# A change to a kernel

A Trainium2 kernel in raw Bass. Each change is traced through the code before it is run; then its result is given, and at the end why.

## The inputs

From the reference program:

~~~python
D_MODEL = 1024
BATCH = 1
SEQ = 1024
DEPTH = 1
GRID_W = 64
CTX_LEN = 256
D_SSD = D_MODEL
SSD_HEADDIM = 64
SSD_HEADS = D_SSD // SSD_HEADDIM
SSD_GROUPS = 4
SSD_HEADS_PER_GROUP = SSD_HEADS // SSD_GROUPS
SSD_STATE = 128
CONV_W = 5
CHUNK = 128
CONV_DIM = D_SSD + 2 * SSD_GROUPS * SSD_STATE
D_FOURIER = D_MODEL // 2
FOURIER_GROUPS = 4
FOURIER_CH = D_FOURIER // FOURIER_GROUPS
D_MIX = D_SSD + D_FOURIER
D_PROJ = D_SSD + CONV_DIM + 2 * SSD_HEADS + D_FOURIER
N_EXPERT_GROUPS = 4
EXPERTS_PER_GROUP = 8
N_EXPERTS = N_EXPERT_GROUPS * EXPERTS_PER_GROUP
TOP_K_INNER = 2
D_EXPERT = D_MODEL // 2
EXPERT_BLOCK = 128
EPS = 1e-6
SSM_WIDTH = D_MODEL // 2
SSM_GROUP_CH = 16
SSM_GROUPS = SSM_WIDTH // SSM_GROUP_CH
SSM_STATE = 64
SGU_WIDTH = D_MODEL // 2
SGU_HEADS = 8
SGU_HEAD_DIM = SGU_WIDTH // SGU_HEADS
SGU_CHUNK = 128
IN_WIDTH = SSM_WIDTH + 2 * SGU_WIDTH
N_GROUPS = 4
N_EXPERTS_2 = N_GROUPS * EXPERTS_PER_GROUP
TOP_K = 2
D_FF_EXPERT = D_MODEL // 2
def setup_inputs(seed=0):
    out = dict(first_inputs(seed))
    for name, value in second_inputs(seed + 1).items():
        if name != "x":
            out[name + "_2"] = value
    return out
def setup_inputs(seed=0):
    import zlib
    import numpy as np
    out = dict(_drawn_inputs(seed))
    spreads = {}
    factors = {}
    for name, (base, spread) in spreads.items():
        noise = np.random.default_rng([zlib.crc32(name.encode()), seed]).standard_normal(out[name].shape)
        drawn = base * np.exp(spread * noise) if base else spread * noise
        out[name] = jnp.asarray(drawn.astype(out[name].dtype))
    for name, factor in factors.items():
        out[name] = (out[name] * factor).astype(out[name].dtype)
    return out
~~~

## The kernel

This version passes the check below. Parts that the changes do not touch are left out, as marked.

~~~python
import math
from contextlib import ExitStack
import concourse.bass as bass
from concourse import mybir
P = 128
D = 1024
SEQ = 1024
T = SEQ // P
J = D // P
N_EXPERTS = 32
# ... lines 11 to 21 stand in the diff
I32 = mybir.dt.int32
U32 = mybir.dt.uint32
ALU = mybir.AluOpType
ACT = mybir.ActivationFunctionType
AX = mybir.AxisListType
def bc(ap, n, axis):
    wide = ap.unsqueeze(axis)
# ... lines 29 to 31 left out
def moe_phase(nc, tag, x_in, mod, norm_w, w_rg, b_rg, w_re, b_re, w_gate, w_up, w_down, yrows, pool_dma, keep):
    xr_dram = nc.dram_tensor(f"{tag}_xr", (SEQ, D), F32, kind="Internal").ap()
    blk_dram = nc.dram_tensor(f"{tag}_blk", (1, 4 * NPAIR), I32, kind="Internal").ap()
    x_t = x_in.rearrange("(t p) d -> t p d", p=P)
    xr_t = xr_dram.rearrange("(t p) d -> t p d", p=P)
    NE, NG = w_gate.shape[0], w_re.shape[0]
# ... lines 38 to 44 stand in the diff
            return ctx.enter_context(nc.sbuf_tensor(f"{tag}_{name}", shape, dt))
        def sem(name):
# ... lines 47 to 49 left out
        X, ident = kept("X", [P, T, D]), kept("ident", [P, P])
        gate1, gate2, ss, rstd = (kept(n, [P, T]) for n in ("gate1", "gate2", "ss", "rstd"))
        pos1, pos2 = kept("pos1", [P, T], I32), kept("pos2", [P, T], I32)
        NB = NPAIR + 2
# ... lines 54 to 66 stand in the diff
            return (gb_dram, ub_dram)[p // 2][e][p % 2] if p < 4 else db_dram[e][p - 4]
        with ExitStack() as c2:
            def sb2(name, shape, dt=F32):
                return c2.enter_context(nc.sbuf_tensor(f"{tag}_{name}", shape, dt))
# ... lines 71 to 86 left out
            iota_p = sb2("iota_p", [P, 1])
            tokf = sb2("tokf", [P, T])
            iota_s = sb2("iota_s", [P, NHI])
# ... lines 90 to 111 left out
            nbig, nsml = sb2("nbig", [P, NE]), sb2("nsml", [P, NE])
            thr = sb2("thr", [P, NE])
            onese = sb2("onese", [P, NE])
            bend, send = sb2("bend", [P, NE]), sb2("send", [P, NE])
            bst, sst = sb2("bst", [P, NE]), sb2("sst", [P, NE])
            sbase, bbase = sb2("sbase", [P, NE]), sb2("bbase", [P, NE])
            half, npair, over, gain = (sb2(n, [P, 1]) for n in ("half", "npair", "over", "gain"))
# ... lines 119 to 122 left out
            early = sb2("early", [P, NE])
# ... lines 124 to 130 stand in the diff
            ps_l = ps2("ps_l", [P, T, 64])
            ps_q = ps2("ps_q", [P, 2, 512])
            ps_r, ps_c = (ps_q[:, 0, h * T * NE:(h + 1) * T * NE].rearrange("p (t e) -> p t e", e=NE) for h in range(2))
            ps_f = ps_q[:, 1, 0:2 * NB].rearrange("p (c i) -> p c i", c=2)
            ps_e = ps_q[:, 0, 0:NB]
# ... lines 136 to 156 left out
            s_ft, s_fi, s_step, s_zero, s_spread, s_we = (sem(k) for k in ("ft", "fi", "step", "zero", "spread", "we"))
            s_st = sem("st")
            s_sr = [sem(f"sr{r}") for r in range(RXS)]
            with nc.Block() as block:
# ... lines 161 to 182 left out
                def _(pool):
# ... lines 184 to 193 left out
                    nc.gpsimd.affine_select(out=SU[:, :], in_=ones[:, :], compare_op=ALU.is_gt, fill=0.0, base=0,
                                            pattern=[[1, P]], channel_multiplier=-1).then_inc(s_const, 1)
                    nc.gpsimd.affine_select(out=ident[:, :], in_=ones[:, :], compare_op=ALU.is_equal, fill=0.0,
                                            base=0, pattern=[[1, P]], channel_multiplier=-1).then_inc(s_const, 1)
# ... lines 198 to 209 stand in the diff
                        pool.wait_ge(s_sr[r], 16 * (T // RXS))
                    pool.wait_ge(s_zero, 3)
                    pool.wait_ge(s_fi, 2)
                    nc.gpsimd.indirect_dma_start(x_a[:, :], None, xr_dram,
                                                 bass.IndirectOffsetOnAxis(ap=idx_a[:, 0:1], axis=0),
                                                 bounds_check=SEQ - 1, oob_is_err=False).then_inc(s_xb[0], 16)
                    nc.gpsimd.indirect_dma_start(x_b[:, :], None, xr_half,
                                                 bass.IndirectOffsetOnAxis(ap=idx_b[:, 0:1], axis=0),
                                                 bounds_check=2 * SEQ - 1, oob_is_err=False).then_inc(s_xb[1], 16)
# ... lines 219 to 302 left out
                def _(v):
                    n = [0]
                    def link(ins):
                        n[0] += 1
                        ins.then_inc(s_d, 1)
                        v.wait_ge(s_d, n[0])
# ... lines 309 to 350 left out
                    v.sem_inc(s_step, 1)
# ... lines 352 to 386 left out
                    n_big, n_sml = bend[:, NE - 1:NE], send[:, NE - 1:NE]
                    v.sem_inc(s_step, 1)
                    link(nc.vector.tensor_tensor(half[:, :], n_big, n_sml, ALU.add))
                    link(nc.vector.tensor_scalar(half[:, :], half[:, :], 0.5, 0.25, ALU.mult, ALU.add))
# ... lines 391 to 397 stand in the diff
                    link(nc.vector.tensor_scalar(sbase[:, :], sbase[:, :], gain[:, 0:1], over[:, 0:1], ALU.mult, ALU.add))
                    link(nc.vector.scalar_tensor_tensor(out=sbase[:, :], in0=sst[:, :], scalar=float(PAIR), in1=sbase[:, :],
                                                        op0=ALU.mult, op1=ALU.add))
                    link(nc.vector.tensor_tensor(sbase[:, :], sbase[:, :], thr[:, :], ALU.subtract))
                    link(nc.vector.tensor_scalar(bbase[:, :], bst[:, :], float(PAIR), None, ALU.mult))
                    v.sem_inc(s_step, 1)
# ... lines 404 to 414 left out
                    for Mk, pos in ((M1, pos1), (M2, pos2)):
# ... lines 416 to 422 left out
                        link(nc.vector.scalar_tensor_tensor(out=pl[:, :], in0=ph[:, :], scalar=-float(SB), in1=posf[:, :],
                                                            op0=ALU.mult, op1=ALU.add))
                        link(nc.vector.tensor_tensor(ol[:, k, :, :], bc(iota_s[:, 0:SB], T, 1), bc(pl[:, :], SB, 2), ALU.is_equal))
# ... lines 426 to 432 stand in the diff
                    link(nc.vector.tensor_scalar(upper[:, :], iota_p[:, :], SB - 0.5, 2.0 * PAD, ALU.is_gt, ALU.add))
                    v.wait_ge(s_ft, 1)
# ... lines 435 to 460 stand in the diff
    xr_dram = nc.dram_tensor(f"{tag}_xr", (SEQ, D), F32, kind="Internal").ap()
    blk_dram = nc.dram_tensor(f"{tag}_blk", (1, 4 * NPAIR), I32, kind="Internal").ap()
    out_t = x_out.rearrange("(t p) d -> t p d", p=P)
    xr_t = xr_dram.rearrange("(t p) d -> t p d", p=P)
    NE, NG = w_gate.shape[0], w_re.shape[0]
# ... lines 466 to 472 stand in the diff
            return ctx.enter_context(nc.sbuf_tensor(f"{tag}_{name}", shape, dt))
        def sem(name):
            return ctx.enter_context(nc.semaphore(f"{tag}_{name}"))
        X = sb("X", [P, T, D])
        ident = sb("ident", [P, P])
        NB = NPAIR + 2
        NHI = NB * PAIR // SB
# ... lines 480 to 486 stand in the diff
        with ExitStack() as products_only:
            mixed, mixed_bytes = alloc(products_only, tag)
        x_a, x_b = sb("xa", [P, D]), sb("xb", [P, D // 2])
# ... lines 490 to 497 stand in the diff
            return (gb_dram, ub_dram)[p // 2][e][p % 2] if p < 4 else db_dram[e][p - 4]
        with ExitStack() as c2:
            size = [4 * (D + D // 2 + 12 * WF)]
            def sb2(name, shape, dt=F32):
                size[0] += 4 * math.prod(shape[1:])
                return c2.enter_context(nc.sbuf_tensor(f"{tag}_{name}", shape, dt))
# ... lines 504 to 510 left out
            nbig, nsml, thr, bend, send, bst, sst, sbase, bbase, early = (
                sb2(n, [P, NE]) for n in ("nbig", "nsml", "thr", "bend", "send", "bst", "sst", "sbase", "bbase", "early"))
# ... lines 513 to 519 stand in the diff
            xs = sb2("xs", [P, RXS, D])
            xT = sb2("xT", [P, J, P])
# ... lines 522 to 527 left out
            iota_e, iota_p = sb2("iota_e", [P, NE]), sb2("iota_p", [P, 1])
            tokf, iota_s = sb2("tokf", [P, T]), sb2("iota_s", [P, NHI])
# ... lines 530 to 545 left out
            s_pos, s_blk, s_ft, s_fi, s_step, s_st, s_zero = (sem(k) for k in ("pos", "blk", "ft", "fi", "step", "st", "zero"))
# ... lines 547 to 551 left out
            with nc.Block() as block:
# ... lines 553 to 579 left out
                def _(pool):
# ... lines 581 to 590 left out
                    nc.gpsimd.affine_select(out=SU[:, :], in_=ones[:, :], compare_op=ALU.is_gt, fill=0.0, base=0,
                                            pattern=[[1, P]], channel_multiplier=-1).then_inc(s_const, 1)
                    nc.gpsimd.affine_select(out=ident[:, :], in_=ones[:, :], compare_op=ALU.is_equal, fill=0.0,
                                            base=0, pattern=[[1, P]], channel_multiplier=-1).then_inc(s_const, 1)
# ... lines 595 to 606 stand in the diff
                        pool.wait_ge(s_sr[r], 16 * (T // RXS))
                    pool.wait_ge(s_zero, 3)
                    pool.wait_ge(s_fi, 2)
                    nc.gpsimd.indirect_dma_start(x_a[:, :], None, xr_dram,
                                                 bass.IndirectOffsetOnAxis(ap=idx_a[:, 0:1], axis=0),
                                                 bounds_check=SEQ - 1, oob_is_err=False).then_inc(s_xb[0], 16)
                    nc.gpsimd.indirect_dma_start(x_b[:, :], None, xr_half,
                                                 bass.IndirectOffsetOnAxis(ap=idx_b[:, 0:1], axis=0),
                                                 bounds_check=2 * SEQ - 1, oob_is_err=False).then_inc(s_xb[1], 16)
# ... lines 616 to 702 left out
                def _(v):
                    n = [0]
                    def link(ins):
                        n[0] += 1
                        ins.then_inc(s_d, 1)
                        v.wait_ge(s_d, n[0])
# ... lines 709 to 785 left out
                    n_big, n_sml = bend[:, NE - 1:NE], send[:, NE - 1:NE]
                    v.sem_inc(s_step, 1)
                    link(nc.vector.tensor_tensor(half[:, :], n_big, n_sml, ALU.add))
                    link(nc.vector.tensor_scalar(half[:, :], half[:, :], 0.5, 0.25, ALU.mult, ALU.add))
# ... lines 790 to 796 stand in the diff
                    link(nc.vector.tensor_scalar(sbase[:, :], sbase[:, :], gain[:, 0:1], over[:, 0:1], ALU.mult, ALU.add))
                    link(nc.vector.scalar_tensor_tensor(out=sbase[:, :], in0=sst[:, :], scalar=float(PAIR), in1=sbase[:, :],
# ... lines 799 to 801 left out
                    v.sem_inc(s_step, 1)
# ... lines 803 to 828 left out
                    link(nc.vector.tensor_reduce(sg[:, :], eg[:, :, :], AX.X, ALU.add))
                    link(nc.vector.scalar_tensor_tensor(out=den[:, :], in0=e2[:, :], scalar=1.0, in1=sg[:, :],
# ... lines 831 to 837 stand in the diff
                    link(nc.vector.tensor_scalar(upper[:, :], iota_p[:, :], SB - 0.5, 2.0 * PAD, ALU.is_gt, ALU.add))
                    v.wait_ge(s_ft, 1)
# ... lines 840 to 865 stand in the diff
    K, R = D // P, 4
    def alloc(to, tag):
        wh, wl = (to.enter_context(nc.sbuf_tensor(f"{tag}_{n}", [P, K, D], F32R)) for n in ("wh", "wl"))
# ... lines 869 to 871 left out
    def programs(nc, tag, ctx, sem, mixed, ring, X, acc, s_mm, s_y, s_x):
# ... lines 873 to 905 left out
        def first(pe):
# ... lines 907 to 928 left out
def moe_tail(nc, tag, sem, X, x_a, ident, ss, rstd, gate1, gate2, pos1, pos2, yrows, s_ga, final_w, out_t):
    NF = D // 2
    with ExitStack() as c2:
        def sb2(name, shape, dt=F32):
            return c2.enter_context(nc.sbuf_tensor(f"{tag}_{name}", shape, dt))
# ... lines 934 to 950 left out
        with nc.Block() as block:
            @block.gpsimd
            def _(pool):
                for t in range(T):
                    if t >= GA:
                        pool.wait_ge(s_cm, t - GA + 1)
                    pool.indirect_dma_start(ya[:, t % GA, :], None, yrows,
                                            bass.IndirectOffsetOnAxis(ap=pos1[:, t:t + 1], axis=0)).then_inc(s_ga[t % GA], 16)
                    pool.indirect_dma_start(yc[:, t % GA, :], None, yrows,
                                            bass.IndirectOffsetOnAxis(ap=pos2[:, t:t + 1], axis=0)).then_inc(s_ga[t % GA], 16)
# ... lines 961 to 963 left out
                def link(ins):
                    n[0] += 1
                    ins.then_inc(s_v, 1)
                    v.wait_ge(s_v, n[0])
# ... lines 968 to 981 left out
            def _(pe):
                for _ in range(20):
                    nc.tensor.matmul(acc[:, 0, 0:P], ident[:, :], ident[:, :], start=True, stop=True)
                for t in range(T):
                    pe.wait_ge(s_a, 2 * t + 2)
                    pe.wait_ge(s_ga[t % GA], 32 * (t // GA + 1))
# ... lines 988 to 1015 left out
def expert_pairs(nc, tag, w_a, w_b, s_wa, s_wb, wide, idx_w, piece_b, NE, NF, xr_dram, xr_half, blk_dram, yrows, ident, s_xb, sem, idx_a, idx_b, x_a, x_b, g2):
    JF = NF // P
    HF = NF // 2
    WF = J // 2 * NF
    assert WF == JF // 2 * D and D == 2 * NF
    with ExitStack() as ctx:
        def sb(name, shape, dt=F32):
            return ctx.enter_context(nc.sbuf_tensor(f"{tag}_{name}", shape, dt))
        def ps(name, shape):
            return ctx.enter_context(nc.psum_tensor(f"{tag}_{name}", shape, F32))
# ... lines 1026 to 1032 stand in the diff
        hT_ah, hT_al = sb("hTah", [P, JF, P], F32R), sb("hTal", [P, JF, P], F32R)
        ring_h, ring_l = sb("ringh", [P, 2, WF], F32R), sb("ringl", [P, 2, WF], F32R)
# ... lines 1035 to 1042 left out
        s_row, s_rw = [sem(f"row{r}") for r in range(2)], [sem(f"roww{p}") for p in range(3)]
# ... lines 1044 to 1047 left out
        s_wh, s_wl, s_ring, s_xTh, s_hTl = (sem(k) for k in ("wh", "wl", "ring", "xTh", "hTl"))
        s_ya, s_yb, s_one, s_g2 = (sem(k) for k in ("yca", "ycb", "one", "g2"))
# ... lines 1050 to 1052 left out
        with nc.Block() as block:
            @block.sync
            def _(sp):
                n = pairs(sp)
                sp.sem_inc(s_used, 6)
                sp.sem_inc(s_wl, 6)
# ... lines 1059 to 1067 left out
            def _(pool):
                n = pairs(pool)
                for s in (s_xta, s_xtb):
                    pool.sem_inc(s, 1)
                def gather(turn, wait, idx, row, src, x, s_xt, r, rows):
                    pool.wait_ge(s_xt, wait + 1)
                    pool.sem_inc(s_one, 1)
                    nc.gpsimd.tensor_copy(row[:, :], idx[:, bass.ds(turn, 1)]).then_inc(s_row[r], 1)
                    pool.wait_ge(s_row[r], wait)
                    pool.sem_inc(s_one, 1)
# ... lines 1078 to 1090 stand in the diff
                    for p in range(3):
                        weights(i, p)
                    gather(i + 2, i + 2, idx_a, row_a, xr_dram, x_a, s_xta, 0, SEQ)
                pool.wait_ge(s_xb[0], 16 * n + 32)
                pool.sem_inc(s_one, 1)
                pool.wait_ge(s_xb[1], 16 * n + 16)
                pool.sem_inc(s_one, 1)
                for s in s_wa:
                    pool.wait_ge(s, 16 * n + 16)
                    pool.sem_inc(s_one, 1)
            @block.tensor
            def _(pe):
                def rows_a(turn):
                    pe.wait_ge(s_xb[0], 16 * turn + 16)
# ... lines 1105 to 1108 left out
                def rows_b(turn):
                    pe.wait_ge(s_xb[1], 16 * turn + 16)
                    pe.sem_inc(s_one, 1)
                    pe.wait_ge(s_xTa, turn + 1)
                    pe.sem_inc(s_one, 1)
# ... lines 1114 to 1116 left out
                def up_a(i, out, u):
                    for h in range(2):
# ... lines 1119 to 1124 left out
                        pe.wait_ge(s_wl, 6 * i + 2 * u + h + 7)
# ... lines 1126 to 1138 left out
                def down_a(i, h):
                    w_h, w_l = (w[:, h, :].rearrange("p (c d) -> p c d", d=D) for w in (ring_h, ring_l))
                    pe.wait_ge(s_wl, 6 * i + h + 11)
# ... lines 1142 to 1162 left out
                pe.wait_ge(s_xb[0], 16)
# ... lines 1164 to 1197 left out
            def _(act):
# ... lines 1199 to 1201 left out
                act.sem_inc(s_sila, 1)
                act.sem_inc(s_sta, 16)
# ... lines 1204 to 1222 stand in the diff
                    act.wait_ge(s_hidb, i + 1)
                    nc.scalar.activation(sil_b[:, :], ps_b[:, 0, :], ACT.Silu).then_inc(s_silb, 1)
# ... lines 1225 to 1230 stand in the diff
                    act.dma_start(y_v[i][0:P], y_a[:, :]).then_inc(s_sta, 16)
# ... lines 1232 to 1235 left out
                act.sem_inc(s_one, 1)
                act.wait_ge(s_stb, 32 * n + 32)
                act.sem_inc(s_one, 1)
            @block.vector
            def _(v):
                for s in (s_hida, s_hidb, s_hta, s_htb, s_hTb, s_ya, s_yb):
                    v.sem_inc(s, 1)
# ... lines 1243 to 1250 left out
                def low(p, h, q):
                    v.wait_ge(s_wh, q + 1)
                    nc.vector.tensor_tensor(ring_l[:, h, :], w_a[p][:, h * WF:(h + 1) * WF], ring_h[:, h, :].bitcast(F32),
                                            ALU.subtract).then_inc(s_wl, 1)
# ... lines 1255 to 1296 left out
def mod_phase(nc, rows, w, b, out):
    G3 = out.shape[1] // 512 // NQ4
    n_r = len(rows)
    R = 6
    with ExitStack() as ctx:
        cs = ctx.enter_context(nc.sbuf_tensor("mod_c", [P, n_r, J], F32))
        sg = ctx.enter_context(nc.sbuf_tensor("mod_s", [P, n_r, J], F32))
        row = ctx.enter_context(nc.sbuf_tensor("mod_r", [P, G3, 512], F32))
        ring = ctx.enter_context(nc.sbuf_tensor("mod_ring", [P, R, NQ4, 512], F32))
        acc = ctx.enter_context(nc.psum_tensor("mod_acc", [P, G3, 512], F32))
        s_w = [ctx.enter_context(nc.semaphore(f"mod_w{r}")) for r in range(R)]
        s_c, s_b, s_silu, s_mm, s_row, s_out = (ctx.enter_context(nc.semaphore(f"mod_{k}"))
# ... lines 1309 to 1350 left out
def mod_tiles(nc, ctx, parts, acc):
    R = 5
# ... lines 1353 to 1357 left out
    row = ctx.enter_context(nc.sbuf_tensor("mt_row", [P, NG, 512], F32))
    ring = ctx.enter_context(nc.sbuf_tensor("mt_ring", [P, R, NQ4, 512], F32))
    s_w = [ctx.enter_context(nc.semaphore(f"mt_w{r}")) for r in range(R)]
    s_c, s_b, s_mm, s_row, s_out = (ctx.enter_context(nc.semaphore(f"mt_{k}"))
# ... lines 1362 to 1411 left out
def mod_chunks(nc, ctx, tag, part, cs, sg, ring, macc, row, one):
    src, w, b, out = part
    R, NA, MC = ring.shape[1], macc.shape[1], ring.shape[2]
# ... lines 1415 to 1426 left out
    def weight(sp, i):
# ... lines 1428 to 1464 left out
H, G, HD, NS, CW = 16, 4, 64, 128, 5
# ... lines 1466 to 1471 left out
def mixer1_in(nc, x_t, c_t, mod, norm1, w_v, conv_w, conv_b, ssd_norm, dt_bias, a_log, ident, masks, cwb, bT, cT,
# ... lines 1473 to 1476 left out
    NCH, RO = F0 + G, 3
# ... lines 1478 to 1494 left out
    with ExitStack() as ctx:
        def sb(name, shape, dt_=F32):
            return ctx.enter_context(nc.sbuf_tensor(f"xp_{name}", shape, dt_))
# ... lines 1498 to 1516 left out
        NMC = mod_part[1].shape[1] // MC
        first = [min(J * NMC, s) for s in (0, 5, 10, 15, 20, 24, 28, 32)]
# ... lines 1519 to 1539 left out
        s_one, s_mask, s_cin, s_ct, s_cw, s_par, s_col, s_din = (
# ... lines 1541 to 1559 left out
        with nc.Block() as block:
            @block.gpsimd
            def _(pool):
                nc.gpsimd.memset(ONE[:, :], 1.0).then_inc(s_one, 1)
                nc.gpsimd.memset(zrow, 0.0).then_inc(s_zr, 1)
                pool.wait_ge(s_one, 1)
                for tile, op, sign in ((ident, ALU.is_equal, 1), (LE_, ALU.is_ge, 1), (GT, ALU.is_gt, -1),
                                       (GE, ALU.is_ge, -1), (LT, ALU.is_gt, 1)):
                    nc.gpsimd.affine_select(out=tile[:, :], in_=ONE[:, :], compare_op=op, fill=0.0, base=0,
                                            pattern=[[sign, P]], channel_multiplier=-sign).then_inc(s_mask, 1)
# ... lines 1570 to 1940 left out
    R = 3
    with ExitStack() as ctx:
        def sb(name, shape):
            return ctx.enter_context(nc.sbuf_tensor(f"ss_{name}", shape, F32))
# ... lines 1945 to 2193 left out
def fourier(nc, f_dram, fh, fl, w_four, dft, rot, mod_parts):
    C, NB = G * P, 2
    CB = C // NB
    with ExitStack() as ctx:
        def sb(name, shape):
            return ctx.enter_context(nc.sbuf_tensor(f"fo_{name}", shape, F32))
# ... lines 2200 to 2327 left out
    R = len(raw)
# ... lines 2329 to 2348 left out
    KY, KF, R, TH, RX = J, G, 4, T // 2, 3
# ... lines 2350 to 2352 left out
        def sb(name, shape, dt_=F32):
            return ctx.enter_context(nc.sbuf_tensor(f"{tag}_{name}", shape, dt_))
# ... lines 2355 to 2483 left out
def mixer1_phase(nc, x, ctx_in, mod, norm1, w_in, conv_w, conv_b, dt_bias, a_log, d_skip, ssd_norm, w_four, w_out,
# ... lines 2485 to 2493 left out
    with ExitStack() as top:
        ident = top.enter_context(nc.sbuf_tensor("x1_ident", [P, P], F32))
# ... lines 2496 to 2498 left out
            def sb(name, shape):
                return mid.enter_context(nc.sbuf_tensor(f"x1_{name}", shape, F32))
# ... lines 2501 to 2510 left out
def store(nc, tag, src, dst):
    with nc.semaphore(f"{tag}_s") as s_st:
# ... lines 2513 to 2560 left out
def merge(nc, ya_dram, gates, w_a, w_b, m_dram, ahead, X):
    with ExitStack() as ctx:
        wh, wl = (ctx.enter_context(nc.sbuf_tensor(f"mg_w{n}", [P, 3, M2, 512], F32R)) for n in "hl")
# ... lines 2564 to 2636 left out
def load(nc, tag, dst, src):
    with nc.semaphore(f"{tag}_s") as s_ld:
# ... lines 2639 to 2643 left out
def mixer2_front(nc, h_t, mod, norm1, w_in, w_gate, b_gate, a_re, a_im, b_re, b_im, c_re, c_im, d_skip, log_step,
                 w_glu, b_glu, ln_g, ln_b, sgu_w, sgu_b, combine, yrows, final_w, ya_dram, yb_dram, gates, area, ahead):
    X, ident, gate1, gate2, ss1, rstd1, pos1, pos2, s_ga = combine
# ... lines 2647 to 2649 left out
    NCH, NB = L0 + M2, G0 + 2
# ... lines 2651 to 2669 left out
    with ExitStack() as ctx:
        def sb(name, shape, dt_=F32, to=ctx):
            return to.enter_context(nc.sbuf_tensor(f"xq_{name}", shape, dt_))
# ... lines 2673 to 2728 left out
        with ExitStack() as st:
# ... lines 2730 to 2760 left out
            s_one, s_mask, s_zf, s_cin, s_ct, s_cw, s_in, s_ls, s_pp, s_par, s_col = (
# ... lines 2762 to 3485 left out
def two_blocks(nc, i, out):
    with ExitStack() as ctx:
        pool_dma = [ctx.enter_context(nc.semaphore(f"pool_dma{k}")) for k in range(2 * POOL_DMA_SEMAPHORES)]
# ... lines 3489 to 3529 left out
~~~

## The check

Each version is built for the chip and then run in the instruction-level simulator with its race detector on. The run must end, and the outputs must be finite and agree with the reference within bounds. A version can fail by a data race, a semaphore race, a deadlock, NaN or inf, wrong values, a read of memory that it has not written, or a refusal by the build. The simulator fills memory that was never written with NaN and refuses most reads of bytes that still belong to an earlier tile.

## Change 1, to the kernel above

~~~diff
--- before.py
+++ after.py
@@ -11,11 +11,12 @@
 SB = 64
 PAIR = P + SB
 NPAIR = 32
+MID = 10
 EPS = 1e-6
 NEG = -1e30
 ROUND = 1.5 * 2.0 ** 23
 TINY = 1e-37
-POOL_DMA_SEMAPHORES = 9
+POOL_DMA_SEMAPHORES = 12
 PAD = 4 * SEQ
 F32 = mybir.dt.float32
 F32R = mybir.dt.float32r
@@ -38,7 +39,7 @@
     EG = NE // NG
     NF = w_gate.shape[2]
     JF = NF // P
-    s_xb, s_ga, s_wa = pool_dma[0:2], pool_dma[2:6], pool_dma[6:9]
+    s_xb, s_ga, s_wa = pool_dma[0:2], pool_dma[2:6], pool_dma[6:12]
     xr_half = xr_dram.rearrange("s (h d) -> (s h) d", h=2)
     with ExitStack() as ctx:
         def sb(name, shape, dt=F32):
@@ -54,13 +55,13 @@
         NHI = NB * PAIR // SB
         WF = J // 2 * NF
         idx_a, idx_b = (sb(n, [P, NB], I32) for n in ("idxa", "idxb"))
-        idx_w, first = sb("idxw", [P, NB], I32), sb("first", [P, 1], I32)
+        idx_w, first = sb("idxw", [P, NB, 2], I32), sb("first", [P, 2], I32)
         x_a, x_b = sb("xa", [P, D]), sb("xb", [P, D // 2])
         w_a = [sb(f"wa{p}", [P, 2 * WF]) for p in range(3)]
         w_b = [sb(f"wb{p}", [P, WF]) for p in range(6)]
         s_wb = [sem(f"wb{p}") for p in range(6)]
-        wide = [w.rearrange("e (p j) f -> (e p) (j f)", j=J) for w in (w_gate, w_up)]
-        wide.append(w_down.rearrange("e (p c) d -> (e p) (c d)", c=JF))
+        wide = [w.rearrange("e (p h j) f -> (e p h) (j f)", h=2, j=J // 2) for w in (w_gate, w_up)]
+        wide.append(w_down.rearrange("e (p h c) d -> (e p h) (c d)", h=2, c=JF // 2))
         gb_dram, ub_dram = (w.rearrange("e (h p j) f -> e h p (j f)", h=2, j=J // 2) for w in (w_gate, w_up))
         db_dram = w_down.rearrange("e (h p c) d -> e h p (c d)", h=2, c=2)
         def piece_b(e, p):
@@ -124,7 +125,8 @@
             later = sb2("later", [P, 1])
             isbig, upper = sb2("isbig", [P, 1]), sb2("upper", [P, 1])
             spread, weight, again = (sb2(n, [P, NB]) for n in ("spread", "weight", "again"))
-            filled = sb2("filled", [P, 1])
+            filled, room, hole, closed, past = (sb2(n, [P, 1]) for n in ("filled", "room", "hole", "closed", "past"))
+            behind, empty = sb2("behind", [P, NE]), sb2("empty", [P, NB])
             idf = sb2("idf", [P, 4])
             ids = sb2("ids", [P, 4], I32)
             ps_t = ps2("ps_t", [P, 2, J, P])
@@ -198,12 +200,13 @@
                     pool.wait_ge(s_wr, 32)
                     nc.gpsimd.tensor_copy(wr[:, :, 0:NG], wrg[:, :, :]).then_inc(s_wrc, 1)
                     nc.gpsimd.tensor_copy(wr[:, :, NG:NG + NE].rearrange("p j (g e) -> p g j e", g=NG), wre[:, :, :, :]).then_inc(s_wrc, 1)
-                    nc.gpsimd.iota(first[:, :], [[0, 1]], base=0, channel_multiplier=1).then_inc(s_zero, 1)
+                    nc.gpsimd.iota(first[:, :], [[1, 2]], base=0, channel_multiplier=2).then_inc(s_zero, 1)
                     pool.wait_ge(s_xs, T)
                     pool.wait_ge(s_zero, 1)
                     for p in range(3):
-                        nc.gpsimd.indirect_dma_start(w_a[p][:, :], None, wide[p],
-                                                     bass.IndirectOffsetOnAxis(ap=first[:, 0:1], axis=0)).then_inc(s_wa[p], 16)
+                        for h in range(2):
+                            nc.gpsimd.indirect_dma_start(w_a[p][:, h * WF:(h + 1) * WF], None, wide[p],
+                                                         bass.IndirectOffsetOnAxis(ap=first[:, h:h + 1], axis=0)).then_inc(s_wa[2 * p + h], 16)
                     nc.gpsimd.memset(x_a[:, :], 0.0).then_inc(s_zero, 1)
                     nc.gpsimd.memset(x_b[:, :], 0.0).then_inc(s_zero, 1)
                     for r in range(RXS):
@@ -391,7 +394,15 @@
                     link(nc.vector.tensor_scalar(half[:, :], half[:, :], ROUND, None, ALU.add))
                     link(nc.vector.tensor_scalar(half[:, :], half[:, :], -ROUND, None, ALU.add))
                     link(nc.vector.tensor_tensor(npair[:, :], half[:, :], n_big, ALU.max))
-                    link(nc.vector.tensor_tensor(over[:, :], n_big, npair[:, :], ALU.subtract))
+                    link(nc.vector.tensor_tensor(room[:, :], npair[:, :], n_big, ALU.subtract))
+                    link(nc.vector.tensor_scalar(behind[:, :], bst[:, :], float(MID), None, ALU.is_ge))
+                    link(nc.vector.scalar_tensor_tensor(out=bst[:, :], in0=behind[:, :], scalar=room[:, 0:1], in1=bst[:, :],
+                                                        op0=ALU.mult, op1=ALU.add))
+                    link(nc.vector.tensor_tensor(behind[:, :], behind[:, :], nbig[:, :], ALU.mult))
+                    link(nc.vector.tensor_reduce(hole[:, :], behind[:, :], AX.X, ALU.add))
+                    link(nc.vector.tensor_tensor(hole[:, :], n_big, hole[:, :], ALU.subtract))
+                    link(nc.vector.tensor_tensor(closed[:, :], hole[:, :], room[:, :], ALU.add))
+                    link(nc.vector.tensor_tensor(over[:, :], hole[:, :], npair[:, :], ALU.subtract))
                     link(nc.vector.tensor_scalar(over[:, :], over[:, :], float(PAIR), None, ALU.mult))
                     link(nc.vector.tensor_scalar(gain[:, :], over[:, :], -1.0, float(P), ALU.mult, ALU.add))
                     link(nc.vector.tensor_scalar(sbase[:, :], sst[:, :], npair[:, 0:1], None, ALU.is_lt))
@@ -426,7 +437,12 @@
                         nc.vector.tensor_tensor(oh[:, k, :, :], bc(iota_s[:, :], T, 1), bc(ph[:, :], NHI, 2), ALU.is_equal)
                         nc.vector.tensor_tensor(ol[:, k, :, :], ol[:, k, :, :], bc(tokf[:, :], SB, 2), ALU.mult).then_inc(s_pos, 1)
                         v.wait_ge(s_pos, k + 1)
-                    link(nc.vector.tensor_scalar(early[:, :], bend[:, :], iota_p[:, 0:1], None, ALU.is_le))
+                    link(nc.vector.tensor_scalar(past[:, :], iota_p[:, :], closed[:, 0:1], -1.0, ALU.is_ge, ALU.mult))
+                    link(nc.vector.scalar_tensor_tensor(out=isbig[:, :], in0=iota_p[:, :], scalar=hole[:, 0:1], in1=past[:, :],
+                                                        op0=ALU.is_lt, op1=ALU.subtract))
+                    link(nc.vector.scalar_tensor_tensor(out=past[:, :], in0=past[:, :], scalar=room[:, 0:1], in1=iota_p[:, :],
+                                                        op0=ALU.mult, op1=ALU.add))
+                    link(nc.vector.tensor_scalar(early[:, :], bend[:, :], past[:, 0:1], None, ALU.is_le))
                     link(nc.vector.tensor_reduce(idf[:, 0:1], early[:, :], AX.X, ALU.add))
                     link(nc.vector.tensor_scalar(early[:, :], send[:, :], iota_p[:, 0:1], None, ALU.is_le))
                     link(nc.vector.tensor_reduce(idf[:, 1:2], early[:, :], AX.X, ALU.add))
@@ -435,26 +451,31 @@
                     nc.vector.tensor_scalar(idx_a[:, :], ps_f[:, 0, :], float(PAD), None, ALU.add).then_inc(s_fi, 1)
                     nc.vector.tensor_scalar(idx_b[:, :], ps_f[:, 1, :], 2.0, upper[:, 0:1], ALU.mult, ALU.add).then_inc(s_fi, 1)
                     link(nc.vector.tensor_scalar(later[:, :], iota_p[:, :], npair[:, 0:1], None, ALU.add))
-                    link(nc.vector.tensor_tensor(later[:, :], later[:, :], n_big, ALU.subtract))
+                    link(nc.vector.tensor_tensor(later[:, :], later[:, :], hole[:, :], ALU.subtract))
                     link(nc.vector.tensor_scalar(early[:, :], send[:, :], later[:, 0:1], None, ALU.is_le))
                     link(nc.vector.tensor_reduce(idf[:, 3:4], early[:, :], AX.X, ALU.add))
-                    link(nc.vector.tensor_tensor(isbig[:, :], iota_p[:, :], n_big, ALU.is_lt))
                     link(nc.vector.tensor_tensor(idf[:, 0:1], idf[:, 0:1], idf[:, 3:4], ALU.subtract))
                     link(nc.vector.scalar_tensor_tensor(out=idf[:, 0:1], in0=idf[:, 0:1], scalar=isbig[:, 0:1], in1=idf[:, 3:4],
                                                         op0=ALU.mult, op1=ALU.add))
-                    link(nc.vector.tensor_scalar(idf[:, 0:2], idf[:, 0:2], float(NE - 1), None, ALU.min))
+                    link(nc.vector.tensor_scalar(idf[:, 1:2], idf[:, 1:2], float(NE - 1), None, ALU.min))
                     link(nc.vector.tensor_copy(idf[:, 2:3], npair[:, :]))
                     nc.vector.tensor_copy(ids[:, :], idf[:, :]).then_inc(s_blk, 1)
                     nc.vector.tensor_scalar(spread[:, :], ident[:, 0:NB], idf[:, 0:1], None, ALU.mult).then_inc(s_spread, 1)
                     v.wait_ge(s_we, 1)
                     link(nc.vector.tensor_scalar(weight[:, :], ps_e, float(P), iota_p[:, 0:1], ALU.mult, ALU.add))
                     link(nc.vector.tensor_tensor(again[:, 1:NB], weight[:, 1:NB], weight[:, 0:NB - 1], ALU.is_equal))
-                    link(nc.vector.tensor_scalar(filled[:, :], n_sml, n_big, npair[:, 0:1], ALU.add, ALU.subtract))
-                    link(nc.vector.tensor_tensor(filled[:, :], filled[:, :], n_big, ALU.max))
+                    link(nc.vector.tensor_scalar(filled[:, :], n_sml, npair[:, 0:1], 0.0, ALU.subtract, ALU.max))
+                    link(nc.vector.tensor_tensor(filled[:, :], filled[:, :], hole[:, :], ALU.add))
                     link(nc.vector.scalar_tensor_tensor(out=again[:, 1:NB], in0=iota_s[:, 1:NB], scalar=filled[:, 0:1],
                                                         in1=again[:, 1:NB], op0=ALU.is_ge, op1=ALU.add))
-                    link(nc.vector.scalar_tensor_tensor(out=idx_w[:, 1:NB], in0=again[:, 1:NB], scalar=8.0 * NE * P,
+                    link(nc.vector.scalar_tensor_tensor(out=again[:, 1:NB], in0=iota_s[:, 1:NB], scalar=npair[:, 0:1],
+                                                        in1=again[:, 1:NB], op0=ALU.is_ge, op1=ALU.add))
+                    link(nc.vector.tensor_scalar(empty[:, :], iota_s[:, 0:NB], closed[:, 0:1], None, ALU.is_ge))
+                    link(nc.vector.tensor_tensor(again[:, 1:NB], again[:, 1:NB], empty[:, 1:NB], ALU.subtract))
+                    link(nc.vector.scalar_tensor_tensor(out=weight[:, 1:NB], in0=again[:, 1:NB], scalar=8.0 * NE * P,
                                                         in1=weight[:, 1:NB], op0=ALU.mult, op1=ALU.add))
+                    for h in range(2):
+                        nc.vector.tensor_scalar(idx_w[:, 1:NB, h], weight[:, 1:NB], 2.0, float(h), ALU.mult, ALU.add).then_inc(s_fi, 1)
         expert_pairs(nc, tag, w_a, w_b, s_wa, s_wb, wide, idx_w, piece_b, NE, NF, xr_dram, xr_half, blk_dram, yrows, ident, s_xb, sem, idx_a, idx_b, x_a, x_b, mod[5 * D:6 * D])
     return X, ident, gate1, gate2, ss, rstd, pos1, pos2, s_ga
 def mixed_moe(nc, tag, mix, mod, norm_w, w_rg, b_rg, w_re, b_re, w_gate, w_up, w_down, final_w, x_out, yrows, pool_dma):
@@ -466,7 +487,7 @@
     EG = NE // NG
     NF = w_gate.shape[2]
     JF = NF // P
-    s_xb, s_ga, s_wa = pool_dma[0:2], pool_dma[2:6], pool_dma[6:9]
+    s_xb, s_ga, s_wa = pool_dma[0:2], pool_dma[2:6], pool_dma[6:12]
     xr_half = xr_dram.rearrange("s (h d) -> (s h) d", h=2)
     with ExitStack() as ctx:
         def sb(name, shape, dt=F32):
@@ -480,7 +501,7 @@
         gate1, gate2, ss, rstd = (sb(n, [P, T]) for n in ("gate1", "gate2", "ss", "rstd"))
         pos1, pos2 = sb("pos1", [P, T], I32), sb("pos2", [P, T], I32)
         idx_a, idx_b = (sb(n, [P, NB], I32) for n in ("idxa", "idxb"))
-        idx_w, first = sb("idxw", [P, NB], I32), sb("first", [P, 1], I32)
+        idx_w, first = sb("idxw", [P, NB, 2], I32), sb("first", [P, 2], I32)
         WF = J // 2 * NF
         RXS = 4
         alloc, programs = mix
@@ -490,8 +511,8 @@
         w_a = [sb(f"wa{p}", [P, 2 * WF]) for p in range(3)]
         w_b = [sb(f"wb{p}", [P, WF]) for p in range(6)]
         s_wb = [sem(f"wb{p}") for p in range(6)]
-        wide = [w.rearrange("e (p j) f -> (e p) (j f)", j=J) for w in (w_gate, w_up)]
-        wide.append(w_down.rearrange("e (p c) d -> (e p) (c d)", c=JF))
+        wide = [w.rearrange("e (p h j) f -> (e p h) (j f)", h=2, j=J // 2) for w in (w_gate, w_up)]
+        wide.append(w_down.rearrange("e (p h c) d -> (e p h) (c d)", h=2, c=JF // 2))
         gb_dram, ub_dram = (w.rearrange("e (h p j) f -> e h p (j f)", h=2, j=J // 2) for w in (w_gate, w_up))
         db_dram = w_down.rearrange("e (h p c) d -> e h p (c d)", h=2, c=2)
         def piece_b(e, p):
@@ -513,7 +534,8 @@
             half, npair, over, gain, later, isbig, upper = (
                 sb2(n, [P, 1]) for n in ("half", "npair", "over", "gain", "later", "isbig", "upper"))
             spread, weight, again = (sb2(n, [P, NB]) for n in ("spread", "weight", "again"))
-            filled = sb2("filled", [P, 1])
+            filled, room, hole, closed, past = (sb2(n, [P, 1]) for n in ("filled", "room", "hole", "closed", "past"))
+            behind, empty = sb2("behind", [P, NE]), sb2("empty", [P, NB])
             idf, ids = sb2("idf", [P, 4]), sb2("ids", [P, 4], I32)
             if mixed_bytes > size[0]:
                 sb2("pad", [P, (mixed_bytes - size[0]) // 4])
@@ -595,12 +617,13 @@
                     pool.wait_ge(s_wr, 32)
                     nc.gpsimd.tensor_copy(wr[:, :, 0:NG], wrg[:, :, :]).then_inc(s_wrc, 1)
                     nc.gpsimd.tensor_copy(wr[:, :, NG:NG + NE].rearrange("p j (g e) -> p g j e", g=NG), wre[:, :, :, :]).then_inc(s_wrc, 1)
-                    nc.gpsimd.iota(first[:, :], [[0, 1]], base=0, channel_multiplier=1).then_inc(s_zero, 1)
+                    nc.gpsimd.iota(first[:, :], [[1, 2]], base=0, channel_multiplier=2).then_inc(s_zero, 1)
                     pool.wait_ge(s_mm, LAST)
                     pool.wait_ge(s_zero, 1)
                     for p in range(3):
-                        nc.gpsimd.indirect_dma_start(w_a[p][:, :], None, wide[p],
-                                                     bass.IndirectOffsetOnAxis(ap=first[:, 0:1], axis=0)).then_inc(s_wa[p], 16)
+                        for h in range(2):
+                            nc.gpsimd.indirect_dma_start(w_a[p][:, h * WF:(h + 1) * WF], None, wide[p],
+                                                         bass.IndirectOffsetOnAxis(ap=first[:, h:h + 1], axis=0)).then_inc(s_wa[2 * p + h], 16)
                     nc.gpsimd.memset(x_a[:, :], 0.0).then_inc(s_zero, 1)
                     nc.gpsimd.memset(x_b[:, :], 0.0).then_inc(s_zero, 1)
                     for r in range(RXS):
@@ -790,7 +813,15 @@
                     link(nc.vector.tensor_scalar(half[:, :], half[:, :], ROUND, None, ALU.add))
                     link(nc.vector.tensor_scalar(half[:, :], half[:, :], -ROUND, None, ALU.add))
                     link(nc.vector.tensor_tensor(npair[:, :], half[:, :], n_big, ALU.max))
-                    link(nc.vector.tensor_tensor(over[:, :], n_big, npair[:, :], ALU.subtract))
+                    link(nc.vector.tensor_tensor(room[:, :], npair[:, :], n_big, ALU.subtract))
+                    link(nc.vector.tensor_scalar(behind[:, :], bst[:, :], float(MID), None, ALU.is_ge))
+                    link(nc.vector.scalar_tensor_tensor(out=bst[:, :], in0=behind[:, :], scalar=room[:, 0:1], in1=bst[:, :],
+                                                        op0=ALU.mult, op1=ALU.add))
+                    link(nc.vector.tensor_tensor(behind[:, :], behind[:, :], nbig[:, :], ALU.mult))
+                    link(nc.vector.tensor_reduce(hole[:, :], behind[:, :], AX.X, ALU.add))
+                    link(nc.vector.tensor_tensor(hole[:, :], n_big, hole[:, :], ALU.subtract))
+                    link(nc.vector.tensor_tensor(closed[:, :], hole[:, :], room[:, :], ALU.add))
+                    link(nc.vector.tensor_tensor(over[:, :], hole[:, :], npair[:, :], ALU.subtract))
                     link(nc.vector.tensor_scalar(over[:, :], over[:, :], float(PAIR), None, ALU.mult))
                     link(nc.vector.tensor_scalar(gain[:, :], over[:, :], -1.0, float(P), ALU.mult, ALU.add))
                     link(nc.vector.tensor_scalar(sbase[:, :], sst[:, :], npair[:, 0:1], None, ALU.is_lt))
@@ -831,7 +862,12 @@
                                                         op0=ALU.add, op1=ALU.mult))
                     link(nc.vector.reciprocal(gate1[:, :], den[:, :]))
                     link(nc.vector.tensor_tensor(gate2[:, :], gate1[:, :], e2[:, :], ALU.mult))
-                    link(nc.vector.tensor_scalar(early[:, :], bend[:, :], iota_p[:, 0:1], None, ALU.is_le))
+                    link(nc.vector.tensor_scalar(past[:, :], iota_p[:, :], closed[:, 0:1], -1.0, ALU.is_ge, ALU.mult))
+                    link(nc.vector.scalar_tensor_tensor(out=isbig[:, :], in0=iota_p[:, :], scalar=hole[:, 0:1], in1=past[:, :],
+                                                        op0=ALU.is_lt, op1=ALU.subtract))
+                    link(nc.vector.scalar_tensor_tensor(out=past[:, :], in0=past[:, :], scalar=room[:, 0:1], in1=iota_p[:, :],
+                                                        op0=ALU.mult, op1=ALU.add))
+                    link(nc.vector.tensor_scalar(early[:, :], bend[:, :], past[:, 0:1], None, ALU.is_le))
                     link(nc.vector.tensor_reduce(idf[:, 0:1], early[:, :], AX.X, ALU.add))
                     link(nc.vector.tensor_scalar(early[:, :], send[:, :], iota_p[:, 0:1], None, ALU.is_le))
                     link(nc.vector.tensor_reduce(idf[:, 1:2], early[:, :], AX.X, ALU.add))
@@ -840,26 +876,31 @@
                     nc.vector.tensor_scalar(idx_a[:, :], ps_f[:, 0, :], float(PAD), None, ALU.add).then_inc(s_fi, 1)
                     nc.vector.tensor_scalar(idx_b[:, :], ps_f[:, 1, :], 2.0, upper[:, 0:1], ALU.mult, ALU.add).then_inc(s_fi, 1)
                     link(nc.vector.tensor_scalar(later[:, :], iota_p[:, :], npair[:, 0:1], None, ALU.add))
-                    link(nc.vector.tensor_tensor(later[:, :], later[:, :], n_big, ALU.subtract))
+                    link(nc.vector.tensor_tensor(later[:, :], later[:, :], hole[:, :], ALU.subtract))
                     link(nc.vector.tensor_scalar(early[:, :], send[:, :], later[:, 0:1], None, ALU.is_le))
                     link(nc.vector.tensor_reduce(idf[:, 3:4], early[:, :], AX.X, ALU.add))
-                    link(nc.vector.tensor_tensor(isbig[:, :], iota_p[:, :], n_big, ALU.is_lt))
                     link(nc.vector.tensor_tensor(idf[:, 0:1], idf[:, 0:1], idf[:, 3:4], ALU.subtract))
                     link(nc.vector.scalar_tensor_tensor(out=idf[:, 0:1], in0=idf[:, 0:1], scalar=isbig[:, 0:1], in1=idf[:, 3:4],
                                                         op0=ALU.mult, op1=ALU.add))
-                    link(nc.vector.tensor_scalar(idf[:, 0:2], idf[:, 0:2], float(NE - 1), None, ALU.min))
+                    link(nc.vector.tensor_scalar(idf[:, 1:2], idf[:, 1:2], float(NE - 1), None, ALU.min))
                     link(nc.vector.tensor_copy(idf[:, 2:3], npair[:, :]))
                     nc.vector.tensor_copy(ids[:, :], idf[:, :]).then_inc(s_blk, 1)
                     nc.vector.tensor_scalar(spread[:, :], ident[:, 0:NB], idf[:, 0:1], None, ALU.mult).then_inc(s_spread, 1)
                     v.wait_ge(s_we, 1)
                     link(nc.vector.tensor_scalar(weight[:, :], ps_e, float(P), iota_p[:, 0:1], ALU.mult, ALU.add))
                     link(nc.vector.tensor_tensor(again[:, 1:NB], weight[:, 1:NB], weight[:, 0:NB - 1], ALU.is_equal))
-                    link(nc.vector.tensor_scalar(filled[:, :], n_sml, n_big, npair[:, 0:1], ALU.add, ALU.subtract))
-                    link(nc.vector.tensor_tensor(filled[:, :], filled[:, :], n_big, ALU.max))
+                    link(nc.vector.tensor_scalar(filled[:, :], n_sml, npair[:, 0:1], 0.0, ALU.subtract, ALU.max))
+                    link(nc.vector.tensor_tensor(filled[:, :], filled[:, :], hole[:, :], ALU.add))
                     link(nc.vector.scalar_tensor_tensor(out=again[:, 1:NB], in0=iota_s[:, 1:NB], scalar=filled[:, 0:1],
                                                         in1=again[:, 1:NB], op0=ALU.is_ge, op1=ALU.add))
-                    link(nc.vector.scalar_tensor_tensor(out=idx_w[:, 1:NB], in0=again[:, 1:NB], scalar=8.0 * NE * P,
+                    link(nc.vector.scalar_tensor_tensor(out=again[:, 1:NB], in0=iota_s[:, 1:NB], scalar=npair[:, 0:1],
+                                                        in1=again[:, 1:NB], op0=ALU.is_ge, op1=ALU.add))
+                    link(nc.vector.tensor_scalar(empty[:, :], iota_s[:, 0:NB], closed[:, 0:1], None, ALU.is_ge))
+                    link(nc.vector.tensor_tensor(again[:, 1:NB], again[:, 1:NB], empty[:, 1:NB], ALU.subtract))
+                    link(nc.vector.scalar_tensor_tensor(out=weight[:, 1:NB], in0=again[:, 1:NB], scalar=8.0 * NE * P,
                                                         in1=weight[:, 1:NB], op0=ALU.mult, op1=ALU.add))
+                    for h in range(2):
+                        nc.vector.tensor_scalar(idx_w[:, 1:NB, h], weight[:, 1:NB], 2.0, float(h), ALU.mult, ALU.add).then_inc(s_fi, 1)
         expert_pairs(nc, tag, w_a, w_b, s_wa, s_wb, wide, idx_w, piece_b, NE, NF, xr_dram, xr_half, blk_dram, yrows, ident, s_xb, sem, idx_a, idx_b, x_a, x_b, mod[5 * D:6 * D])
         moe_tail(nc, tag, sem, X, x_a, ident, ss, rstd, gate1, gate2, pos1, pos2, yrows, s_ga, final_w, out_t)
 def mixed_output(nc, m_dram, w_v, x_rows, gate):
@@ -1026,7 +1067,7 @@
         xT_ah, xT_al = sb("xTah", [P, J, P], F32R), sb("xTal", [P, J, P], F32R)
         xT_b = sb("xTb", [P, J // 2, P])
         row_a, row_b = (sb(n, [P, 1], I32) for n in ("rowa", "rowb"))
-        row_w = [sb(f"roww{p}", [P, 1], I32) for p in range(3)]
+        row_w = [sb(f"roww{p}", [P, 1, 2], I32) for p in range(3)]
         sil_a, sil_b = sb("sila", [P, NF]), sb("silb", [P, HF])
         hid_a, hid_b = sb("hida", [P, NF]), sb("hidb", [P, HF])
         hT_b = sb("hTb", [P, JF // 2, P])
@@ -1078,13 +1119,18 @@
                     pool.indirect_dma_start(x[:, :], None, src, bass.IndirectOffsetOnAxis(ap=row[:, :], axis=0),
                                             bounds_check=rows - 1, oob_is_err=False).then_inc(s_xb[r], 16)
                 def weights(i, p):
-                    pool.wait_ge(s_wl, 6 * i + 2 * p + 8)
+                    pool.wait_ge(s_wl, 6 * i + 2 * p + 7)
                     pool.sem_inc(s_one, 1)
-                    nc.gpsimd.tensor_copy(row_w[p][:, :], idx_w[:, bass.ds(i + 1, 1)]).then_inc(s_rw[p], 1)
+                    nc.gpsimd.tensor_copy(row_w[p][:, :, :], idx_w[:, bass.ds(i + 1, 1), :]).then_inc(s_rw[p], 1)
                     pool.wait_ge(s_rw[p], i + 1)
                     pool.sem_inc(s_one, 1)
-                    pool.indirect_dma_start(w_a[p][:, :], None, wide[p], bass.IndirectOffsetOnAxis(ap=row_w[p][:, :], axis=0),
-                                            bounds_check=NE * P - 1, oob_is_err=False).then_inc(s_wa[p], 16)
+                    for h in range(2):
+                        if h == 1:
+                            pool.wait_ge(s_wl, 6 * i + 2 * p + 8)
+                            pool.sem_inc(s_one, 1)
+                        pool.indirect_dma_start(w_a[p][:, h * WF:(h + 1) * WF], None, wide[p],
+                                                bass.IndirectOffsetOnAxis(ap=row_w[p][:, 0, h:h + 1], axis=0),
+                                                bounds_check=2 * NE * P - 1, oob_is_err=False).then_inc(s_wa[2 * p + h], 16)
                 gather(1, 1, idx_a, row_a, xr_dram, x_a, s_xta, 0, SEQ)
                 with pool.Fori(0, n) as i:
                     gather(i + 1, i + 1, idx_b, row_b, xr_half, x_b, s_xtb, 1, 2 * SEQ)
@@ -1204,19 +1250,19 @@
                 act.sem_inc(s_stb, 32)
                 def high(p, h):
                     nc.scalar.activation(ring_h[:, h, :], w_a[p][:, h * WF:(h + 1) * WF], ACT.Copy).then_inc(s_wh, 1)
-                act.wait_ge(s_wa[0], 16)
                 for h in range(2):
+                    act.wait_ge(s_wa[h], 16)
                     high(0, h)
                 n = pairs(act)
                 with act.Fori(0, n) as i:
-                    act.wait_ge(s_wa[1], 16 * i + 16)
                     for h in range(2):
+                        act.wait_ge(s_wa[2 + h], 16 * i + 16)
                         act.wait_ge(s_ring, 6 * i + h + 1)
                         high(1, h)
                     act.wait_ge(s_hida, i + 1)
                     nc.scalar.activation(sil_a[:, :], ps_ga[:, :], ACT.Silu).then_inc(s_sila, 1)
-                    act.wait_ge(s_wa[2], 16 * i + 16)
                     for h in range(2):
+                        act.wait_ge(s_wa[4 + h], 16 * i + 16)
                         act.wait_ge(s_ring, 6 * i + h + 3)
                         high(2, h)
                     act.wait_ge(s_used, 6 * i + 10)
@@ -1225,6 +1271,7 @@
                     act.wait_ge(s_wa[0], 16 * i + 32)
                     act.wait_ge(s_ring, 6 * i + 5)
                     high(0, 0)
+                    act.wait_ge(s_wa[1], 16 * i + 32)
                     act.wait_ge(s_ring, 6 * i + 6)
                     high(0, 1)
                     act.wait_ge(s_ya, i + 2)
~~~

### Trace

1. Hunks in order.
- Constants: `MID = 10`; `POOL_DMA_SEMAPHORES` 9 to 12.
- `s_wa = pool_dma[6:12]`, six semaphores.
- `idx_w` becomes [P, NB, 2], `first` [P, 2]; `wide` rows are split into halves.
- New tiles `room, hole, closed, past, behind, empty`.
- `first` iota; six prologue gathers into `w_a[p]` halves on `s_wa[2p+h]`.
- Vector: hole placement, `bst` shifted, `over` from `hole`.
- Vector: `past`, `isbig`, `early`.
- Vector: `later`, the clamp narrowed to `idf[:, 1:2]`, `filled`, `again`, `empty`, `weight`, two `idx_w` writes with `.then_inc(s_fi, 1)`.
- The same hunks again in `mixed_moe`.
- `expert_pairs`: `row_w` [P, 1, 2]; `weights` split with waits 7 and 8 on `s_wl`; ACT waits per half.

2. Shapes. NF = 512, J = 8, WF = 4·512 = 2048. `wide[0]` is "(e p h) (j f)": 32·128·2 = 8192 rows of 2048 values, row = 2·(128e + p) + h. Row d = 8p + 4h + j, the same bytes as half h of the old row. For `w_down`, c = 2 gives 2·1024 = 2048 values. `bounds_check=2 * NE * P - 1` = 8191 fits. The iota `[[1, 2]]` with multiplier 2 gives 2p + h, expert 0. Consistent.

3. Semaphore count and space. `pool_dma` holds 24 instead of 18; the Trainium skill (Trainium Architecture) gives 256 semaphores per core. SBUF grows by about 136 + 4 + 16 + 128 + 136 bytes per partition. Neither total can be formed, since the other allocations are left out.

4. `s_wa` counts. The prologue gives 16 to each of six. `weights(i, p)` adds 16 to `s_wa[2p]` and `s_wa[2p+1]`. ACT waits on `s_wa[2+h]` and `s_wa[4+h]` at 16i + 16: trip 0 needs 16, the prologue; trip 5 needs 96, through `weights(4, ·)`. The waits `s_wa[0]`, `s_wa[1]` at 16i + 32 need `weights(i, 0)`. The tail `for s in s_wa: pool.wait_ge(s, 16 * n + 16)` matches n loop gathers plus one. Every count is reached.

5. Can a gather overwrite a half still being read? `s_wl` starts at 6 and `low(p, h)` of trip i raises it to 6 + 6i + 2p + h + 1, as the PE wait `6 * i + 2 * u + h + 7` confirms. Half 0 waits for 6i + 2p + 7, which is `low(p, 0)`; half 1 for + 8, `low(p, 1)`. Trip 0, p = 0: 7 and 8; trip 3, p = 2: 29 and 30. `low` follows `v.wait_ge(s_wh, q + 1)`, so the ACT read in `high` is finished too. Closed by those two waits.

6. Is `row_w[p]` rewritten while a gather of trip i−1 still reads it? The copy in trip i waits for `low(p, 0)` of trip i only. That implies `high(p, 0)`, which followed the wait on `s_wa[2p]`, so the h = 0 gather of trip i−1 is complete. The h = 1 gather reads `row_w[p][:, 0, 1:2]` and signals `s_wa[2p+1]`.
Run p = 1, i = 1. The copy waits `s_wl >= 15`, which is `low(1, 0)` of trip 1, after `high(1, 0)`, after `act.wait_ge(s_wa[2], 32)`. ACT waits for `s_wa[3] >= 32` only afterwards, before `high(1, 1)`. The last wait on `s_wa[3]` in the chain is trip 0's, at 16, the prologue gather that uses `first`. So the gather `weights(0, 1)`, h = 1, is not known complete when `tensor_copy(row_w[1][:, :, :], ...)` rewrites both columns.
For p = 0, i = 1: the wait is 13, `low(0, 0)` of trip 1, after `high(0, 0)` at the end of ACT trip 0, after `s_wa[0] >= 32`. The new `act.wait_ge(s_wa[1], 16 * i + 32)` stands after that `high`. Same gap.
Does queue order close it? The gather is issued earlier on the Pool queue, but the Trainium skill (DMA: Bandwidth & Descriptors) says the only ordering an author has for a DMA is its full completion count, and that nothing orders DMAs across engines; completion of the h = 0 gather says nothing of the later h = 1 gather. Between the two on Pool stand waits on `s_xta`, `s_xtb`, `s_row`, `s_rw`, `s_wl`, none on `s_wa`. The old wait, + 8, came after the single gather that read the index. The vector loop is left out; `low` as printed waits on `s_wh` alone. The read of the index by the gather and the rewrite are unordered from trip 1 on.

7. The `idx_w` writes. Both read `weight[:, 1:NB]` after a `link`, so that read is ordered. They write interleaved columns h = 0, 1, disjoint elements, int32 out of fp32 as before. They are no longer linked; `s_fi` goes to 3 and 4 with no printed wait, and the first reader sits in the next `nc.Block()`. `pool.wait_ge(s_fi, 2)` needs the first two increments from the same engine, with linked instructions between them and the new pair, so 2 is met by `idx_b` only. Column 0 of `idx_w` is never read: `bass.ds(i + 1, 1)`.

8. First writes. `room`, `behind`, `hole`, `closed` are written before use; `past` is written, read by `isbig`, then rewritten, each linked. `again[:, 0]` is not read; `empty` is written over 0:NB. All operands are SBUF tiles from partition 0.

9. Routing by hand. With 2048 assignments over 32 experts, take n_big = 14, n_sml = 20: half = 17, npair = 17, room = 3. Experts with `bst >= 10` hold 4 blocks: hole = 10, closed = 13, their `bst` moves to 13..16. Slot 12: past = 12, isbig = 0, later = 12 + 17 − 10 = 19, small block 19. `over` = (10 − 17)·192 places small 17 at slot 10. filled = 3 + 10 = 13. Slot 13: past = 10, isbig = 0 − (−1) = 1; `again` = eq + 1 + 0 − 1 = eq, so it loads. With n_sml = 19, slot 12 is empty: id 32, again = 1, skipped; slot 13 compares against weight 32·128 + p, unequal thanks to the removed clamp, so it loads. Slots from 17: again ≥ 1, index out of bounds, skipped. Largest index about 2·(2·32768 + 4223) + 1, exact in fp32. Slot 0 uses expert 0 as before. Whether `ids[:, 0]`, now up to 32, is used as an index is in lines left out.

10. Weighing. Counts close, so no deadlock; the routing arithmetic agrees on the cases run; no build fault is found in the printed lines. The gap in step 6 is structural: for any n ≥ 2 the copy into `row_w[p]` at trip 1 has no semaphore chain to the h = 1 gather of trip 0 that reads it. The forecast is a data race on `row_w`, first at `weights(1, 0)`, ahead of any value fault.

Verdict before the run: it fails with a data race (chance of passing: 27 in 100).

### Result

The version failed with a data race.

~~~text
RaceCondition: Single-core race (core 0)
WRITE(m1_roww0) without proper synchronization with prior op READ(m1_roww0) that updates pool_dma7 to 32, but this WRITE only waited on pool_dma7 >= 16.
Prior Instruction I-8025 :  PL DMACopy out=[dt.float32@m1_wa0_set+2048:[[4096, 128], [1, 2048]]] in=[dt.float32@in_w_eg_dram_set:[[2048, 8192], [1, 2048]], dt.int32@m1_roww0_set+1:[[2, 128], [1, 1]], R[Pool_val_8191_8023]] queue=qPoolDynamic mode=Copy oob_is_err=False cce_op=AluOpType.bypass single_packet=False ant_dge_precooked=False  update:S[pool_dma7]+=16
Current Instruction I-8007 :  PL TensorCopy out=[dt.int32@m1_roww0_set:[[2, 128], [1, 2]]] in=[dt.int32@m1_idxw_set:R[Pool_tmp_8012][[68, 128], [1, 2]]]  update:S[m1_roww0]++1
~~~

## Trying a fix

Step 6 found this in its p = 0, i = 1 case. `pool_dma7` is `s_wa[1]`: the trip 0 gather of half 1 raises it to 32 while reading `m1_roww0`, and the rewriting TensorCopy has only 16 behind it. The copy needs that completion.

~~~diff
--- before.py
+++ after.py
@@ -1121,4 +1121,6 @@
                 def weights(i, p):
                     pool.wait_ge(s_wl, 6 * i + 2 * p + 7)
+                    pool.sem_inc(s_one, 1)
+                    pool.wait_ge(s_wa[2 * p + 1], 16 * i + 16)
                     pool.sem_inc(s_one, 1)
                     nc.gpsimd.tensor_copy(row_w[p][:, :, :], idx_w[:, bass.ds(i + 1, 1), :]).then_inc(s_rw[p], 1)
~~~

The prologue and i loop gathers give exactly 16 * i + 16, so the wait covers every earlier half 1 gather for all three p. These are issued before the wait, and the next increment is issued after it: no deadlock or semaphore race should follow. Half 0 already has the chain through `s_wa[2 * p]`. Remaining risks are the value 32 in `ids`, read in left-out lines, register use, and routing faults that the race hid. A pass is likely. Chance of passing: 80 in 100.

The patched version passed the check.

The pass confirms that no pair of accesses in either expert phase is reported once the copy waits; the patched version was not run on a chip. The patch cures the fault for all three p. It gives up one overlap: the half 0 gather of a trip can no longer be issued while the same p's half 1 gather of the trip before is in flight. The forecast's doubts about `ids`, register use and routing rest partly on left-out lines, and none showed in this run.

## Why change 1 failed

The rule that decides the case comes from the Trainium skill, DMA: Bandwidth & Descriptors: only the full completion count shows that a DMA has finished, and a shared queue is no substitute. An index tile is a source of its gather, so its rewrite needs that count as well.

Before the change one gather read the whole index, and the `s_wl` wait at + 8 followed ACT's wait on that gather's `s_wa[p]`.

Whether a chip would come to harm depends on when the gather reads its index tile, which is unsettled here (not run).

The trace in hindsight. Step 6 decided it with "For p = 0, i = 1: the wait is 13", and step 10 placed the first report at `weights(1, 0)`.

Steps 5 and 6 inferred the numbering of `s_wl` from the PE waits, since the vector loop is left out; the message agrees with it. Step 7 left the unlinked `idx_w` writes to the block boundary, and step 9 used guessed counts (14, 20, 19). The patched version keeps those writes and the narrowed clamp, so both doubts are settled for these inputs in the simulator only. No second fault showed.

To carry over. When one indirect gather is split into several with their own semaphores and a shared index tile, check that the rewrite of the tile is ordered behind the completion count of every gather that reads it. A wait moved earlier to suit the first half may no longer imply the second.
